# A change to a kernel

A Trainium2 kernel in Tile. Each change is traced through the code before it is run; then its result is given, and at the end why.

## The inputs

From the reference program:

~~~python
D_MODEL = 1024
BATCH = 1
SEQ = 2048
DEPTH = 1
DEC_BATCH = 1
DEC_SEQ = 512
PAST_LEN = 128
D_MIX = D_MODEL
D_RWKV = D_MIX // 2
D_ATTN = D_MIX - D_RWKV
RWKV_HEAD = 64
N_RWKV_HEADS = D_RWKV // RWKV_HEAD
ATTN_HEAD = 64
N_ATTN_HEADS = D_ATTN // ATTN_HEAD
DECAY_LORA = 64
ICLR_LORA = 64
RWKV_COLS = 4 * D_RWKV + DECAY_LORA + ICLR_LORA
ATTN_COLS = 4 * D_ATTN
D_IN = RWKV_COLS + ATTN_COLS
N_DIR = 2
GRID_W = 64
NA_ROWS = 8
NA_COLS = 16
RMS_EPS = 1e-6
LNX_EPS = 64e-5
kernel_name = 'hybrid_rwkv7_natten2d_encoder'
_first_inputs = setup_inputs
_narrow_inputs = setup_inputs
~~~

The reference program's inputs, by name, type and shape:

~~~text
x_prompt: float32 [1, 2048, 1024]
x_sample: float32 [1, 512, 1024]
norm_g: float32 [1, 1024]
w_in: float32 [1, 1024, 4224]
shift_mu: float32 [1, 2176]
w0: float32 [1, 2, 512]
w_up: float32 [1, 2, 64, 512]
a0: float32 [1, 2, 512]
a_up: float32 [1, 2, 64, 512]
k_k: float32 [1, 512]
k_a: float32 [1, 512]
r_k: float32 [1, 8, 64]
lnx_g: float32 [1, 512]
lnx_b: float32 [1, 512]
q_norm_g: float32 [1, 64]
k_norm_g: float32 [1, 64]
rpb: float32 [1, 8, 15, 31]
w_out: float32 [1, 1024, 1024]
~~~

## The kernel

This version passes the check below. Parts that the changes do not touch are left out, as marked.

~~~python
import numpy as np
import concourse.bass as bass
import concourse.bass_isa as bass_isa
import concourse.tile as tile
from concourse import mybir
F32 = mybir.dt.float32
F32R = mybir.dt.float32r
F16 = mybir.dt.float16
I32 = mybir.dt.int32
AF = mybir.ActivationFunctionType
ALU = mybir.AluOpType
AX = mybir.AxisListType
PSUM = bass.MemoryType.PSUM
DRAM = bass.MemoryType.DRAM
NTOK = 2560
NTILE = 20
HALF_C = 0.5 * float(np.exp(-0.5))
LN_2_14 = float(14.0 * np.log(2.0))
NEG = -1.0e30
IN_NAMES = [
    "x", "wr", "wa", "wo", "ng", "mu", "up", "w0", "a0", "kk", "ka", "rk", "lg", "lb", "gq", "gk",
    "b_top", "b_mid", "b_bot", "b_smp", "ident", "mask", "sgn", "smask", "blk",
]
def tile_order():
    t = np.arange(NTOK).reshape(5, 8, 4, 16).transpose(0, 2, 1, 3)
    return t.reshape(-1)
def score_masks():
    s = np.arange(64)[:, None]
    t = np.arange(64)[None, :]
    before = (s < t).astype(np.float32)
    upto = {0: (s <= t).astype(np.float32), 1: ((63 - s) >= t).astype(np.float32)}
    out = np.zeros((2, 128, 128), np.float32)
    for d in range(2):
        out[d, :64, :64] = before
        out[d, :64, 64:] = -upto[d]
        out[d, 64:, :64] = before
        out[d, 64:, 64:] = upto[d]
    return np.ascontiguousarray(out.transpose(1, 0, 2))
# ... lines 39 to 43 left out
    for name, (r0, k0, nr, rows) in kinds.items():
        per = []
        for ct in range(4):
# ... lines 47 to 60 left out
def layouts(inp):
# ... lines 62 to 66 left out
        for part in (1, 0, 2, 3):
# ... lines 68 to 73 left out
    res = {
# ... lines 75 to 81 left out
        "gq": np.tile(a["q_norm_g"][0], 2)[:, None], "gk": np.tile(a["k_norm_g"][0], 2)[:, None],
# ... lines 83 to 85 left out
        "smask": np.tile(np.concatenate([np.zeros(1), np.ones(64)]).astype(np.float32), (128, 8)),
# ... lines 87 to 91 left out
    def __init__(self, buf, steps, arr, dt):
        self.buf, self.steps, self.arr, self.dt = buf, steps, arr, dt
    @property
    def shape(self):
        return self.arr.shape
    def __getitem__(self, idx):
        return Ref(self.buf, self.steps + (lambda a: a[idx],), self.arr[idx], self.dt)
    def first_partition(self):
        return (self.arr.ctypes.data - self.buf.arr.ctypes.data) // self.buf.arr.strides[0]
    def rearrange(self, pat, **sizes):
        return Ref(self.buf, self.steps + (lambda a: a.rearrange(pat, **sizes),), view_rearrange(self.arr, pat, sizes),
                   self.dt)
    def to_broadcast(self, shape):
        shape = list(shape)
        return Ref(self.buf, self.steps + (lambda a: a.to_broadcast(shape),), np.broadcast_to(self.arr, shape), self.dt)
    def bitcast(self, dt):
        return Ref(self.buf, self.steps + (lambda a: a.bitcast(dt),), self.arr, dt)
    def real(self):
        a = self.buf.real()[:]
        for f in self.steps:
            a = f(a)
        return a
# ... lines 114 to 141 left out
    def __init__(self, make, shape, dt, psum, prior):
        super().__init__(self, (), np.empty(shape, np.dtype("V%d" % mybir.dt.size(dt))), dt)
        self.make, self.psum, self.prior, self.tile = make, psum, prior, None
        self.wrote, self.read, self.before, self.closed = [], [], [], False
    def real(self):
        if self.tile is None:
            self.tile = self.make()
        return self.tile
class Plan:
    ENGINES = ("tensor", "vector", "scalar", "gpsimd", "sync")
    NOTICE = {"tensor": {"tensor": 0.0, "vector": 0.2, "scalar": 0.2, "gpsimd": 0.2, "sync": 0.19},
# ... lines 153 to 156 left out
    def __init__(self, tc):
        self.tc, self.ops, self.boost = tc, [], 0
    def pool(self, bufs=1, **kw):
        return PlanPool(self, self.tc.alloc_tile_pool(bufs=bufs, **kw), kw.get("space") == PSUM, bufs)
    def engine(self, name):
        return PlanEngine(self, name)
    def add(self, eng, call, args, kw):
        out = kw["out"] if "out" in kw else args[0]
        writes = [a for a in (out, kw.get("accum_out")) if isinstance(a, Ref)]
# ... lines 166 to 194 left out
    def cost(eng, call, out, reads, kw):
# ... lines 196 to 214 left out
        return (0.068 + n * (0.00104 if two or psum else 0.00052) + (0.061 if n > 1 else 0) * pointers)
    def run(self):
        import heapq
        ops = self.ops
# ... lines 219 to 229 left out
        dma = 0.0
        def release(op):
            t = max([0.0] + [q.end + self.NOTICE[q.eng][op.eng] for q in op.deps if q.end is not None])
            heapq.heappush(future[op.eng], (t, op.prio, op.n, op))
# ... lines 234 to 238 left out
        while left:
# ... lines 240 to 248 left out
            if best is None:
                raise RuntimeError("the plan's buffers wait for each other")
            start, e = best
            queue = ready[e]
# ... lines 253 to 278 left out
class ArrayClock:
    WINDOW = 4096 / 1200.0
    def __init__(self):
        self.fast, self.window, self.work = False, 0, {}
    def advance(self, start):
        w = int(start / self.WINDOW)
        while self.window < w:
            busy = self.work.pop(self.window, 0.0) / self.WINDOW
            self.fast = busy >= (0.41 if self.fast else 0.77)
            self.window += 1
    def wants_full(self, start):
        self.advance(start)
        if not self.fast:
            return True
        left = (self.window + 1) * self.WINDOW - start
        return self.work.get(self.window, 0.0) + 0.45 * left < 0.43 * self.WINDOW
    def run(self, start, op):
        self.advance(start)
        if op.args[0].first_partition():
            return 0.055
        cost, rows = op.cost * (1 if self.fast else 2), op.args[1].shape[0]
        x, end = start, start + cost
        while x < end:
            w = int(x / self.WINDOW + 1e-9)
            y = min(end, (w + 1) * self.WINDOW)
            self.work[w] = self.work.get(w, 0.0) + (y - x) * rows / 128.0
            x = y if y > x else end
        return cost
def same(a, b):
    return a.shape == b.shape and a.strides == b.strides and a.ctypes.data == b.ctypes.data
def overlap(a, b):
    try:
        return np.shares_memory(a, b, max_work=300)
    except np.exceptions.TooHardError:
        return True
class Op:
    __slots__ = ("gid", "n", "eng", "call", "args", "kw", "cost", "prio", "deps", "users", "left", "start", "end",
                 "done")
    def __init__(self, n, eng, call, args, kw, cost, prio):
        self.n, self.eng, self.call, self.args, self.kw, self.cost, self.prio = n, eng, call, args, kw, cost, prio
        self.deps, self.users, self.left, self.end, self.done = set(), [], 0, None, False
    def full(self):
        return self.args[1].shape[0] == 128 and not self.args[0].first_partition()
    def bytes(self):
        return next(a.arr.nbytes for a in self.args if isinstance(a, Ref))
    def issue(self, nc):
        real = lambda a: a.real() if isinstance(a, Ref) else a
        getattr(getattr(nc, self.eng), self.call)(*[real(a) for a in self.args],
                                                  **{k: real(v) for k, v in self.kw.items()})
class PlanEngine:
    def __init__(self, plan, name):
        self.plan, self.name = plan, name
    def __getattr__(self, call):
        return lambda *args, **kw: self.plan.add(self.name, call, args, kw)
class PlanPool:
    def __init__(self, plan, pool, psum, bufs):
        self.plan, self.pool, self.psum, self.bufs, self.turns = plan, pool, psum, bufs, {}
    def tile(self, shape, dt, name, tag=None, bufs=None):
        tag, bufs = tag or name, bufs or self.bufs
        turn = self.turns.setdefault(tag, [])
        b = Buf(lambda: self.pool.tile(shape, dt, tag=tag, name=name, bufs=bufs), shape, dt, self.psum,
                turn[-bufs] if len(turn) >= bufs else None)
        turn.append(b)
        return b
    def release(self):
        self.pool.release()
def encoder_layer(tc, x, wr, wa, wo, ng, mu, up, w0, a0, kk, ka, rk, lg, lb, gq, gk,
                  b_top, b_mid, b_bot, b_smp, ident, mask, sgn, smask, blk, y):
    plan = Plan(tc)
    T, V, S, G, D = (plan.engine(e) for e in Plan.ENGINES)
    biases = [b_top, b_mid, b_mid, b_bot, b_smp]
    cst = plan.pool(name="cst", bufs=1)
    dr = plan.pool(name="dr", bufs=1, space=DRAM)
    ps = plan.pool(name="ps", bufs=2, space=PSUM)
    def bank(tag, n=512):
        return ps.tile([128, n], F32, tag=tag, name=tag)
    def const(src, shape, name):
        t = cst.tile(shape, F32, name=name)
        D.dma_start(t, src)
        return t
    idt = const(ident, [128, 128], "idt")
    ngt = const(ng, [128, 8], "ngt")
    mut = const(mu, [128, 17], "mut")
    ang = cst.tile([128, 8], F32, name="ang")
    V.scalar_tensor_tensor(out=ang, in0=ngt, scalar=-1.0, in1=ngt, op0=ALU.mult, op1=ALU.max)
    hmu = cst.tile([128, 17], F32, name="hmu")
    omu = cst.tile([128, 17], F32, name="omu")
    V.tensor_scalar(out=hmu, in0=mut, scalar1=0.5, scalar2=None, op0=ALU.mult)
    V.tensor_scalar(out=omu, in0=mut, scalar1=-1.0, scalar2=1.0, op0=ALU.mult, op1=ALU.add)
    def dram(shape, name, dt=F32):
        return dr.tile(shape, dt, name=name)
    zl = [dram([128, 512], f"zl{b}") for b in range(5)]
    zrk = [[dram([2, 128, 512], f"zrk{p}_{b}") for b in range(5)] for p in range(4)]
    zvg = [[dram([2, 128, 512], f"zvg{p}_{b}") for b in range(5)] for p in range(4)]
    vtok = [[dram([2, 512, 128], f"vtok{p}_{b}") for b in range(5)] for p in range(4)]
    ssd = [[dram([2, 8, 2, 64], f"ssd{p}_{b}") for b in range(5)] for p in range(4)]
    qtd = [[dram([128, 512], f"qtd{b}_{p}") for p in range(4)] for b in range(5)]
    vad = dram([NTOK, 512], "vad")
    sgd = [dram([4, 128, 512], f"sgd{b}") for b in range(5)]
    xd = [dram([2, 128, 8, 512], f"xd{b}", F16) for b in range(5)]
    mixd = [[dram([128, 128], f"mix{i}_{k}") for k in range(8)] for i in range(NTILE)]
    def rsqrt(pool, v, n, tag):
        r = pool.tile([128, n], F32, tag="rsr" + tag, name="rsq_r")
        t = pool.tile([128, n], F32, tag="rst" + tag, name="rsq_t")
        V.tensor_scalar(out=r[:].bitcast(I32), in0=v[:].bitcast(I32), scalar1=1, scalar2=-1,
                        op0=ALU.logical_shift_right, op1=ALU.bitwise_xor)
        V.tensor_scalar(out=r[:].bitcast(I32), in0=r[:].bitcast(I32), scalar1=0x5F3759E0, scalar2=None, op0=ALU.add)
        for _ in range(4):
            V.tensor_tensor(out=t, in0=r, in1=r, op=ALU.mult)
            V.tensor_tensor(out=t, in0=t, in1=v, op=ALU.mult)
            V.tensor_scalar(out=t, in0=t, scalar1=-0.5, scalar2=1.5, op0=ALU.mult, op1=ALU.add)
            V.tensor_tensor(out=r, in0=r, in1=t, op=ALU.mult)
        return r
    def natural(ap):
        return ap.rearrange("p (r t c) -> p t r c", t=4, c=16)
    def tiled(ap):
        return ap.rearrange("p (t r c) -> p t r c", t=4, c=16)
    def wprep(pool, src, n, tag, stage=2, keep=2):
        w = pool.tile([128, 8, n], F32, tag=tag + "w", name="w_" + tag, bufs=stage)
        D.dma_start(w, src)
        am = pool.tile([128, 8], F32, tag=tag + "am", name="am")
        V.tensor_reduce(out=am, in_=w, op=ALU.max, axis=AX.X, apply_absolute_value=True)
        V.tensor_tensor(out=am, in0=am, in1=ang, op=ALU.mult)
        m1 = pool.tile([128, 4], F32, tag=tag + "m", name="m1", bufs=keep + 1)
        V.tensor_reduce(out=m1[:, 0:1], in_=am, op=ALU.max, axis=AX.X)
        G.partition_all_reduce(m1[:, 1:2], m1[:, 0:1], 128, bass_isa.ReduceOp.max)
        V.tensor_scalar(out=m1[:, 1:2], in0=m1[:, 1:2], scalar1=1e-20, scalar2=None, op0=ALU.max)
        V.reciprocal(m1[:, 2:3], m1[:, 1:2])
        gs = pool.tile([128, 8], F32, tag=tag + "gs", name="gs")
        V.tensor_scalar(out=gs, in0=ngt, scalar1=m1[:, 2:3], scalar2=2.0 ** 14, op0=ALU.mult, op1=ALU.mult)
        V.tensor_scalar(out=m1[:, 3:4], in0=m1[:, 1:2], scalar1=2.0 ** -24, scalar2=None, op0=ALU.mult)
        V.tensor_tensor(out=w, in0=w, in1=gs[:, :, None].to_broadcast([128, 8, n]), op=ALU.mult)
        hi = pool.tile([128, 8, n], F16, tag=tag + "h", name="hi_" + tag, bufs=keep)
        lo = pool.tile([128, 8, n], F16, tag=tag + "l", name="lo_" + tag, bufs=keep)
        S.copy(out=hi, in_=w)
        G.tensor_tensor(out=lo, in0=w, in1=hi, op=ALU.subtract)
        return hi, lo, m1
    xpool = plan.pool(name="xpool", bufs=1)
    xh = [xpool.tile([128, 8, 512], F16, name=f"xh{b}") for b in range(5)]
    xl = [xpool.tile([128, 8, 512], F16, name=f"xl{b}") for b in range(5)]
    apool = plan.pool(name="apool", bufs=1)
    kT = apool.tile([128, 4, NTOK], F32, name="kT")
    vsc = apool.tile([128, 2], F32, name="vsc")
    p1 = plan.pool(name="p1", bufs=2)
    if True:
        gqt = p1.tile([128, 1], F32, name="gqt", bufs=1)
        gkt = p1.tile([128, 1], F32, name="gkt", bufs=1)
        D.dma_start(gqt, gq)
        D.dma_start(gkt, gk)
        gq8 = p1.tile([128, 1], F32, name="gq8", bufs=1)
        V.tensor_scalar(out=gq8, in0=gqt, scalar1=0.125, scalar2=None, op0=ALU.mult)
        for b in range(5):
            xt = [None] * 4
            ss = p1.tile([128, 4], F32, tag="ss", name="ss")
            for j in range(4):
                xt[j] = p1.tile([128, 1024], F32, tag="xt", name="xt", bufs=4)
                D.dma_start(xt[j], x[4 * b + j])
                jk = p1.tile([128, 1024], F32, tag="jk", name="jk", bufs=1)
                S.activation(out=jk, in_=xt[j], func=AF.Square, accum_out=ss[:, j:j + 1])
            V.tensor_scalar(out=ss, in0=ss, scalar1=1.0 / 1024, scalar2=1e-6, op0=ALU.mult, op1=ALU.add)
            rs = rsqrt(p1, ss, 4, "x")
            V.tensor_scalar(out=rs, in0=rs, scalar1=1024.0, scalar2=None, op0=ALU.mult)
            for j in range(4):
                V.tensor_scalar(out=xt[j], in0=xt[j], scalar1=rs[:, j:j + 1], scalar2=None, op0=ALU.mult)
            for k in range(8):
                pt = bank("tr")
                for j in range(4):
                    T.transpose(pt[:, j * 128:(j + 1) * 128], xt[j][:, k * 128:(k + 1) * 128], idt)
                S.copy(out=xh[b][:, k], in_=pt)
                V.tensor_tensor(out=xl[b][:, k], in0=pt, in1=xh[b][:, k], op=ALU.subtract)
            D.dma_start(xd[b][0], xh[b])
            D.dma_start(xd[b][1], xl[b])
        for gi, kind, e in [(g, kd, e) for g, kd in ((1, "k"), (2, "v"), (0, "q"), (3, "g")) for e in range(2)]:
            hi, lo, m1 = wprep(p1, wa[gi, e], 256, "wa")
            if kind == "v":
                V.tensor_scalar(out=vsc[:, e:e + 1], in0=m1[:, 1:2], scalar1=2.0 ** -6, scalar2=None, op0=ALU.mult)
            if kind == "g":
                hs = p1.tile([128, 1], F32, tag="hs", name="hs")
                V.tensor_scalar(out=hs, in0=m1[:, 3:4], scalar1=0.5, scalar2=None, op0=ALU.mult)
            ec = slice(256 * e, 256 * e + 256)
            for b in range(5):
                if kind in "kq":
                    z = p1.tile([128, 4, 256], F32, tag="z", name="z", bufs=2)
                    ss = p1.tile([128, 16], F32, tag="ssq", name="ssq")
                for j in range(4):
                    pa = bank("acc", n=256)
                    n = 0
                    for wt, xx in ((lo, xh), (hi, xl), (hi, xh)):
                        for k in range(8):
                            T.matmul(pa, xx[b][:, k, j * 128:(j + 1) * 128], wt[:, k], start=n == 0, stop=n == 23)
                            n += 1
                    if kind in "kq":
                        S.activation(out=z[:, j], in_=pa, func=AF.Copy, scale=m1[:, 3:4])
                        sq = p1.tile([128, 256], F32, tag="sq", name="sq")
                        G.tensor_tensor(out=sq, in0=z[:, j], in1=z[:, j], op=ALU.mult)
                        V.tensor_reduce(out=ss[:, j * 4:j * 4 + 4], in_=sq[:].rearrange("p (h d) -> p h d", d=64),
                                        op=ALU.add, axis=AX.X)
                    elif kind == "v":
                        vt = p1.tile([128, 256], F32, tag="gz", name="vt", bufs=3)
                        S.activation(out=vt, in_=pa, func=AF.Copy, scale=2.0 ** -19)
                        dst = vad[b * 512:(b + 1) * 512, ec].rearrange("(r t c) e -> t r c e", t=4, c=16)
                        D.dma_start(dst[j], vt)
                    else:
                        gz = p1.tile([128, 256], F32, tag="gz", name="gz", bufs=3)
                        th = p1.tile([128, 256], F32, tag="sq", name="gth")
                        S.activation(out=gz, in_=pa, func=AF.Copy, scale=m1[:, 3:4])
                        S.activation(out=th, in_=pa, func=AF.Tanh, scale=hs)
                        V.scalar_tensor_tensor(out=gz, in0=th, scalar=1.0, in1=gz, op0=ALU.add, op1=ALU.mult)
                        D.dma_start(sgd[b][j][:, ec], gz)
                if kind in "kq":
                    V.tensor_scalar(out=ss, in0=ss, scalar1=1.0 / 64, scalar2=1e-6, op0=ALU.mult, op1=ALU.add)
                    rs = rsqrt(p1, ss, 16, "n")
                    zv = z[:].rearrange("p j (h d) -> p (j h) d", d=64)
                    V.tensor_tensor(out=zv, in0=zv, in1=rs[:, :, None].to_broadcast([128, 16, 64]), op=ALU.mult)
                    for p in range(2):
                        pt = bank("tr")
                        for j in range(4):
                            T.transpose(pt[:, j * 128:(j + 1) * 128], z[:, j, p * 128:(p + 1) * 128], idt)
                        if kind == "q":
                            qt = p1.tile([128, 512], F32, tag="qt", name="qt")
                            S.activation(out=qt, in_=pt, func=AF.Copy, scale=gq8)
                            D.dma_start(qtd[b][2 * e + p], qt)
                        else:
                            S.activation(out=natural(kT[:, 2 * e + p, b * 512:(b + 1) * 512]), in_=tiled(pt[:]),
                                         func=AF.Copy, scale=gkt)
    print("phase 1", plan.run())
    p1.release()
    kkt = cst.tile([128, 4], F32, name="kkt")
    D.dma_start(kkt, kk)
    bkt = cst.tile([128, 128], F32, name="bkt")
    D.dma_start(bkt, blk)
    pool_keep = [5]
    def rwkv_weights(pool, gi):
        hi, lo, m1 = wprep(pool, wr[gi], 128, "wr", 1, pool_keep[0])
        return {"gi": gi, "p": (gi - 1) // 4, "part": "krvg"[(gi - 1) % 4] if gi else "l", "hi": hi, "lo": lo, "m1": m1}
    def rwkv_block(pool, take, W, b, xhb, xlb):
        pa = take()
        n = 0
        for wt, xx in (("lo", xhb), ("hi", xlb), ("hi", xhb)):
            for k in range(8):
                T.matmul(pa, W[wt][:, k], xx[:, k], start=n == 0, stop=n == 23)
                n += 1
        ub = pool.tile([128, 514], F32, tag="ub", name="ub", bufs=6)
        S.activation(out=natural(ub[:, 1:513]), in_=tiled(pa[:]), func=AF.Copy, scale=W["m1"][:, 3:4])
        last = W.pop("last", None)
        if last is None:
            G.memset(ub[:, 0:1], 0.0)
        else:
            G.tensor_copy(ub[:, 0:1], last[:, 512:513])
            G.tensor_copy(last[:, 513:514], ub[:, 1:2])
            shifted(pool, take, W, b - 1, last)
        if b < 3:
            W["last"] = ub
        else:
            G.memset(ub[:, 513:514], 0.0)
            shifted(pool, take, W, b, ub)
    def shifted(pool, take, W, b, ub):
        gi, p, part = W["gi"], W["p"], W["part"]
        temp = lambda shape, name: pool.tile(shape, F32, tag="sm", name=name, bufs=4)
        sm = temp([128, 512], "sm")
        G.tensor_tensor(out=sm, in0=ub[:, 0:512], in1=ub[:, 2:514], op=ALU.add)
        z = temp([128, 512], "zz")
        S.activation(out=z, in_=ub[:, 1:513], func=AF.Copy, scale=omu[:, gi:gi + 1])
        V.scalar_tensor_tensor(out=z, in0=sm, scalar=hmu[:, gi:gi + 1], in1=z, op0=ALU.mult, op1=ALU.add)
        if part == "l":
            S.activation(out=z[0:64], in_=z[0:64], func=AF.Tanh)
            D.dma_start(zl[b], z)
        elif part == "k":
# ... lines 547 to 551 left out
            s2 = pool.tile([2, 2, 512], F32, tag="ssq2", name="s2", bufs=1)
            for d in range(2):
                dst = s2[:, d].rearrange("p (c s) -> p c s", s=64)
                V.tensor_copy(dst[:, :, ::-1] if d else dst, pq[0:2].rearrange("p (c s) -> p c s", s=64))
                D.dma_start(ssd[p][b][d].rearrange("c h t -> h c t"), dst)
        elif part == "r":
            D.dma_start(zrk[p][b][0], z)
        elif part == "v":
            D.dma_start(zvg[p][b][0], z)
            for d in range(2):
# ... lines 562 to 567 left out
                for j in range(4):
                    T.transpose(pt[:, j * 128:(j + 1) * 128], z[:, j * 128:(j + 1) * 128], idt)
                vt = temp([128, 4, 128], "vt2")
                S.copy(out=vt[:].rearrange("p j d -> p (j d)"), in_=pt)
                D.dma_start(vtok[p][b][d].rearrange("(j s) d -> s j d", s=128), vt)
        else:
            th = temp([128, 512], "gth2")
            S.activation(out=th, in_=z, func=AF.Tanh, scale=0.5)
            V.scalar_tensor_tensor(out=z, in0=th, scalar=1.0, in1=z, op0=ALU.add, op1=ALU.mult)
            D.dma_start(zvg[p][b][1], z)
    p2 = plan.pool(name="p2", bufs=2)
    p3 = plan.pool(name="p3", bufs=2)
    def attention():
        for ct in range(4):
            w0c = (0, 8, 24, 32)[ct]
            vb = {}
            def vblock(g):
                if g not in vb:
                    st = p3.tile([128, 512], F32, tag="vst", name="vst", bufs=1)
                    src = vad[g * 256:(g + 1) * 256].rearrange("(r c) e -> r c e", c=64)
                    D.dma_start(st, src[:, w0c:w0c + 32])
                    h = p3.tile([128, 512], F16, tag="vh", name="vh", bufs=5)
                    l = p3.tile([128, 512], F16, tag="vl", name="vl", bufs=5)
                    S.copy(out=h, in_=st)
                    G.tensor_tensor(out=l, in0=st, in1=h, op=ALU.subtract)
                    vb[g] = (h, l)
                return vb[g]
            for rb in range(5):
                g0, ng_ = ((0, 3), (1, 4), (3, 4), (5, 3), (8, 2))[rb]
                nk = ng_ * 128
                blocks = [vblock(g0 + i) for i in range(ng_)]
                qt = p3.tile([128, 4, 128], F32, tag="qt", name="aqt")
                for p in range(4):
                    D.dma_start(qt[:, p], qtd[rb][p][:, ct * 128:(ct + 1) * 128])
                sg = p3.tile([128, 512], F32, tag="sg", name="asg", bufs=1)
                D.dma_start(sg, sgd[rb][ct])
                po = bank("o")
                sums = p3.tile([128, 8], F32, tag="sums", name="sums")
                for h in range(8):
                    l0, hp = (h % 2) * 64, h // 2
                    sc = bank("sc")
                    keys = kT[l0:l0 + 64, hp, g0 * 256:(g0 + ng_) * 256].rearrange("p (r c) -> p r c", c=64)
                    T.matmul(sc[:, 0:nk], qt[l0:l0 + 64, hp], keys[:, :, w0c:w0c + 32], start=True, stop=True)
                    bt = p3.tile([128, 512], F32, tag="bt", name="bt", bufs=3)
                    D.dma_start(bt[:, 0:nk], biases[rb][ct, h])
                    m = p3.tile([128, 2], F32, tag="m", name="m", bufs=4)
                    V.tensor_tensor_reduce(out=bt[:, 0:nk], in0=sc[:, 0:nk], in1=bt[:, 0:nk], scale=1.0, scalar=-3e38,
                                           op0=ALU.add, op1=ALU.max, accum_out=m[:, 0:1])
                    V.tensor_scalar(out=m[:, 1:2], in0=m[:, 0:1], scalar1=-1.0, scalar2=LN_2_14,
                                    op0=ALU.mult, op1=ALU.add)
                    pe = p3.tile([128, 512], F32, tag="pe", name="pe")
                    S.activation(out=pe[:, 0:nk], in_=bt[:, 0:nk], func=AF.Exp, bias=m[:, 1:2],
                                 accum_out=sums[:, h:h + 1])
                    pt = bank("tr")
                    for i in range(ng_):
                        T.transpose(pt[:, i * 128:(i + 1) * 128], pe[:, i * 128:(i + 1) * 128], idt)
                    ph = p3.tile([128, 512], F16, tag="ph", name="ph")
                    pl = p3.tile([128, 512], F16, tag="pl", name="pl")
                    S.copy(out=ph[:, 0:nk], in_=pt[:, 0:nk])
                    V.tensor_tensor(out=pl[:, 0:nk], in0=pt[:, 0:nk], in1=ph[:, 0:nk], op=ALU.subtract)
                    n = 0
                    for i in range(ng_):
                        vh, vl = blocks[i]
                        cs = slice(i * 128, (i + 1) * 128)
                        for pp, vv in ((pl, vh), (ph, vl), (ph, vh)):
                            T.matmul(po[:, h * 64:(h + 1) * 64], pp[:, cs], vv[:, h * 64:(h + 1) * 64],
                                     start=n == 0, stop=n == 3 * ng_ - 1)
                            n += 1
                V.reciprocal(sums, sums)
                for e in range(2):
                    V.tensor_scalar(out=sums[:, 4 * e:4 * e + 4], in0=sums[:, 4 * e:4 * e + 4], scalar1=vsc[:, e:e + 1],
                                    scalar2=None, op0=ALU.mult)
                o = p3.tile([128, 512], F32, tag="o", name="ao")
                V.tensor_tensor(out=o[:].rearrange("p (h d) -> p h d", d=64),
                                in0=po[:].rearrange("p (h d) -> p h d", d=64),
                                in1=sums[:, :, None].to_broadcast([128, 8, 64]), op=ALU.mult)
                G.tensor_tensor(out=o, in0=o, in1=sg, op=ALU.mult)
                pt = bank("tr")
                for i in range(4):
                    T.transpose(pt[:, i * 128:(i + 1) * 128], o[:, i * 128:(i + 1) * 128], idt)
                mx = p3.tile([128, 4, 128], F32, tag="o", name="amx")
                S.copy(out=mx[:].rearrange("p i q -> p (i q)"), in_=pt)
                for i in range(4):
                    D.dma_start(mixd[4 * rb + ct][4 + i], mx[:, i])
    attention()
    Ws = [rwkv_weights(p2, gi) for gi in range(5)]
    for b in (4, 0, 1, 2, 3):
        for W in Ws:
            rwkv_block(p2, lambda: bank("acc"), W, b, xh[b], xl[b])
    print("phase 2", plan.run())
    p3.release()
    p2.release()
    apool.release()
    xpool.release()
    ps.release()
    ps3 = plan.pool(name="ps3", bufs=2, space=PSUM)
    c3 = plan.pool(name="c3", bufs=1)
    NJ, NAK, RK, NY = 4, 1, 2, 3
    p4 = plan.pool(name="p4", bufs=2)
    def bank3(tag="acc"):
        return ps3.tile([128, 512], F32, tag=tag, name="b_" + tag, bufs={"z": 2, "u": 2, "acc": 2, "inv": 1, "in": 1}[tag])
    def const3(src, shape, name):
        t = c3.tile(shape, F32, name=name)
        D.dma_start(t, src)
        return t
    w0t = const3(w0, [128, 8], "w0t")
# ... lines 674 to 682 left out
        V.tensor_scalar(out=t, in0=t, scalar1=0.5, scalar2=None, op0=ALU.mult)
    oka = c3.tile([128, 4], F32, name="oka")
    V.tensor_scalar(out=oka, in0=kat, scalar1=-1.0, scalar2=1.0, op0=ALU.mult, op1=ALU.add)
    rkb = c3.tile([128, 4, 128], F32, name="rkb")
    for p in range(4):
        V.tensor_scalar(out=rkb[:, p], in0=bkt, scalar1=rkt[:, p:p + 1], scalar2=None, op0=ALU.mult)
    s2s = []
    for i in range(2):
        t = c3.tile([128, 8, 65], F32, name=f"s2_{i}")
        G.memset(t[:, :, 0:1], 0.0)
        s2s.append(t)
    sts = [[], []]
    for d in range(2):
        for i in range(3):
            t = c3.tile([128, 128], F32, name=f"st{d}_{i}")
            G.memset(t, 0.0)
            sts[d].append(t)
    turn = [0, 0]
    bd = [[dram([2, 128, 512], f"bd{p}_{b}") for b in range(5)] for p in range(4)]
    yd = [[dram([128, 512], f"yd{p}_{b}") for b in range(5)] for p in range(4)]
    steps = []
    for p in range(4):
        steps.append((p, (4, 4)))
        for i in range(4):
            steps.append((p, (i, 3 - i)))
    cnt = [0]
    ydone, state = set(), {}
    chunks = lambda ap: ap.rearrange("p (c s) -> p c s", s=64)
    def prep(p, d, b):
        J = {"p": p, "d": d, "b": b, "first": b in ((0, 4), (3, 4))[d]}
        rt = p4.tile([128, 8, 64], F32, tag="rt", name="rt", bufs=RK)
        kt = p4.tile([128, 8, 64], F32, tag="kt", name="kt", bufs=RK)
        upt = p4.tile([128, 128], F32, tag="upt", name="upt")
        D.dma_start(upt, up[:, d, p * 128:(p + 1) * 128])
        lw = p4.tile([128, 512], F32, tag="lw", name="lw", bufs=1)
# ... lines 718 to 720 left out
        i = 4 * d + p
        pw = bank3()
        T.matmul(pw, upt[0:64], lw[0:64], start=True, stop=True)
        s2 = s2s[cnt[0] % 2]
        cnt[0] += 1
        S.activation(out=s2[:, :, 1:65], in_=chunks(pw[:]), func=AF.Tanh, scale=0.5, bias=w0t[:, i:i + 1])
        pb = bank3()
        T.matmul(pb, upt[64:128], lw[64:128], start=True, stop=True)
        tha = p4.tile([128, 8, 64], F32, tag="tha", name="tha", bufs=1)
        S.activation(out=tha, in_=chunks(pb[:]), func=AF.Tanh, scale=0.5, bias=a0t[:, i:i + 1])
        V.tensor_scalar(out=s2[:, :, 1:65], in0=s2[:, :, 1:65], scalar1=1.0, scalar2=None, op0=ALU.add)
        Em = p4.tile([128, 8, 65], F32, tag="Em", name="Em", bufs=1)
        flat = Em[:].rearrange("p c s -> p (c s)")
        V.tensor_tensor_scan(flat, smt, s2[:].rearrange("p c s -> p (c s)"), 0.0, ALU.mult, ALU.add)
        E = p4.tile([128, 8, 65], F32, tag="E", name="E", bufs=1)
        S.activation(out=E[:].rearrange("p c s -> p (c s)"), in_=flat, func=AF.Exp, scale=HALF_C)
        S.activation(out=flat, in_=flat, func=AF.Exp, scale=-HALF_C)
        J["g"] = gt = p4.tile([128, 8], F32, tag="gt", name="gt", bufs=6)
        G.tensor_copy(gt, Em[:, :, 64])
        J["QR"] = QR = p4.tile([128, 8, 2, 64], F32, tag="QR", name="QR", bufs=NJ)
        AK = p4.tile([128, 8, 2, 64], F32, tag="AK", name="AK", bufs=NAK)
        K = AK[:, :, 1, ::-1] if d else AK[:, :, 1]
        S.activation(out=QR[:, :, 0], in_=kt[:, :, ::-1] if d else kt, func=AF.Copy, scale=kkt[:, p:p + 1])
        V.scalar_tensor_tensor(out=AK[:, :, 0], in0=tha[:, :, ::-1] if d else tha, scalar=1.0, in1=QR[:, :, 0],
                               op0=ALU.add, op1=ALU.mult)
        S.activation(out=tha, in_=tha, func=AF.Identity, scale=kat[:, p:p + 1], bias=oka[:, p:p + 1])
# ... lines 747 to 758 left out
        J["SC"] = SC = p4.tile([128, 8, 2, 128], F32, tag="SC", name="SC", bufs=NJ)
        both = lambda ap: ap.rearrange("p a s -> p (a s)")
# ... lines 761 to 769 left out
        J["AT"] = AT = p4.tile([128, 8, 128], F32, tag="AT", name="AT", bufs=NJ)
# ... lines 771 to 776 left out
    def inverse(jobs):
        p = jobs[0]["p"]
        ad = dr.tile([64, 1024], F32, tag="ad", name="ad", bufs=2)
        units = lambda ap: ap.rearrange("p c h t -> p (c h) t")
# ... lines 781 to 785 left out
        mt = p4.tile([64, 32, 32], F32, tag="mt", name="mt", bufs=1)
        D.dma_start(mt[:].rearrange("p s t -> p (s t)"), ad)
        rs = p4.tile([64, 32], F32, tag="rs", name="rs")
        for d, J in enumerate(jobs):
            D.dma_start(rs[32 * d:32 * d + 32], ssd[p][J["b"]][d].rearrange("c h (k t) -> (c h k) t", t=32))
        V.tensor_scalar(out=rs, in0=rs, scalar1=1e-24, scalar2=2.0, op0=ALU.max, op1=ALU.mult)
        V.reciprocal(rs, rs)
        nrs = p4.tile([64, 32], F32, tag="nrs", name="nrs")
        V.tensor_scalar(out=nrs, in0=rs, scalar1=-1.0, scalar2=None, op0=ALU.mult)
        X = p4.tile([64, 32, 32], F32, tag="X", name="X", bufs=1)
        tmp = p4.tile([64, 256], F32, tag="tmp", name="tmp", bufs=1)
# ... lines 797 to 807 left out
        td = dr.tile([2, 64, 1024], F32, tag="td", name="td", bufs=2)
        D.dma_start(td[0], X[:].rearrange("p s t -> p (s t)"))
        D.dma_start(td[1], mt[:].rearrange("p s t -> p (s t)"))
        for d, J in enumerate(jobs):
            SC = J["SC"]
            SU = units(SC[:])
# ... lines 814 to 817 left out
            t11 = p4.tile([32, 16, 32], F32, tag="t11", name="t11", bufs=1)
            D.dma_start(t11, t_[0])
            bs = p4.tile([64, 16, 32], F32, tag="bs", name="bs", bufs=1)
# ... lines 821 to 828 left out
            J["UV"] = UV = p4.tile([128, 8, 128], F32, tag="UV", name="UV", bufs=4)
            D.dma_start(UV[64:128], vtok[p][J["b"]][d].rearrange("(c s) d -> s c d", s=64))
    def next_state(d):
        turn[d] = (turn[d] + 1) % 3
        return sts[d][turn[d]]
    def chain_chunk(J, c, yt):
# ... lines 835 to 851 left out
        zs = p4.tile([64, 128], F32, tag=f"zs{d}", name="zs")
        S.copy(out=zs, in_=pz[0:64, 0:128])
        for h in range(2):
            l0 = 64 * h
            T.matmul(pu[0:64, l0:l0 + 64], SC[0:64, c, h, 0:64], zs[:, l0:l0 + 64], start=True, stop=True)
        S.copy(out=UV[0:64, c], in_=pu[0:64, 0:128])
        for h in range(2):
            l0 = 64 * h
            T.matmul(pu[l0:l0 + 64, 128:192], AT[:, c, l0:l0 + 64], UV[:, c, l0:l0 + 64], start=True, stop=True)
        S1 = next_state(d)
        scale = not (d == 1 and last_of_job)
        for l, q in halves:
            src = pu[l, 128:192]
            if S0 is None:
                if scale:
                    V.tensor_scalar(out=S1[l, q], in0=src, scalar1=gt[l, gcol:gcol + 1], scalar2=None, op0=ALU.mult)
                else:
                    V.tensor_copy(S1[l, q], src)
            elif scale:
                junk = p4.tile([128, 1], F32, tag="junk", name="junk", bufs=4)
                V.tensor_tensor_reduce(out=S1[l, q], in0=src, in1=S0[l, q], scale=gt[l, gcol:gcol + 1], scalar=0.0,
                                       op0=ALU.add, op1=ALU.max, accum_out=junk[l])
            else:
                V.tensor_tensor(out=S1[l, q], in0=src, in1=S0[l, q], op=ALU.add)
        state[d] = S1
        for h in range(2):
# ... lines 878 to 880 left out
        r0, y0 = 64 * (c % 2), (c // 2) * 128
        S.copy(out=yt[r0:r0 + 64, y0:y0 + 128], in_=pz[64:128, 0:128])
    def finish_job(J, t):
        p, b = J["p"], J["b"]
        if (p, b) not in ydone:
            ydone.add((p, b))
            D.dma_start(yd[p][b], t)
            return
        y1 = p4.tile([128, 512], F32, tag="fy", name="fy", bufs=1)
        D.dma_start(y1, yd[p][b])
        G.tensor_tensor(out=t, in0=t, in1=y1, op=ALU.add)
        t3 = t[:].rearrange("p (g e) -> p g e", e=64)
        mean = p4.tile([128, 8], F32, tag="mean", name="mean")
        V.tensor_reduce(out=mean, in_=t3, op=ALU.add, axis=AX.X)
        V.tensor_scalar(out=mean, in0=mean, scalar1=1.0 / 64, scalar2=None, op0=ALU.mult)
        G.tensor_tensor(out=t3, in0=t3, in1=mean[:, :, None].to_broadcast([128, 8, 64]), op=ALU.subtract)
        sq = y1
        S.activation(out=sq, in_=t, func=AF.Square)
        var = p4.tile([128, 8], F32, tag="var", name="var")
        V.tensor_reduce(out=var, in_=sq[:].rearrange("p (g e) -> p g e", e=64), op=ALU.add, axis=AX.X)
        V.tensor_scalar(out=var, in0=var, scalar1=1.0 / 64, scalar2=64e-5, op0=ALU.mult, op1=ALU.add)
        rs = rsqrt(p4, var, 8, "f")
        G.tensor_tensor(out=t3, in0=t3, in1=rs[:, :, None].to_broadcast([128, 8, 64]), op=ALU.mult)
        vt = p4.tile([128, 512], F32, tag="fv", name="fv", bufs=1)
        gt = p4.tile([128, 512], F32, tag="fg", name="fg", bufs=1)
        D.dma_start(vt, zvg[p][b][0])
        D.dma_start(gt, zvg[p][b][1])
        pb = bank3("inv")
        rd = p4.tile([128, 2, 512], F32, tag="rd", name="rd", bufs=1)
        D.dma_start(rd, bd[p][b].rearrange("d p s -> p d s"))
        V.tensor_tensor(out=rd[:, 0], in0=rd[:, 0], in1=rd[:, 1], op=ALU.add)
        T.matmul(pb, rkb[:, p], rd[:, 0], start=True, stop=True)
        V.tensor_tensor(out=vt, in0=pb, in1=vt, op=ALU.mult)
        pt = bank3("inv")
        for j in range(4):
            T.transpose(pt[:, j * 128:(j + 1) * 128], t[:, j * 128:(j + 1) * 128], idt)
        yn = sq
        S.activation(out=yn, in_=pt, func=AF.Identity, scale=lgt[:, p:p + 1], bias=lbt[:, p:p + 1])
        G.tensor_tensor(out=yn, in0=yn, in1=vt, op=ALU.add)
        G.tensor_tensor(out=tiled(vt[:]), in0=natural(yn[:]), in1=natural(gt[:]), op=ALU.mult)
        for j in range(4):
            D.dma_start(mixd[4 * b + j][p], vt[:, j * 128:(j + 1) * 128])
    N = len(steps)
    J = {}
    def do_prep(n):
        if n < N:
            p, bs = steps[n]
            J[n] = [prep(p, d, bs[d]) for d in range(2)]
    def do_inverse(n):
        if n < N:
            inverse(J[n])
    pool_keep[0] = 4
    feeds = [(p, b) for p in range(1, 4) for b in (4, 0, 1, 2, 3)]
    Wp = {}
    def feed(n):
        if n >= len(feeds):
            return
        p, b = feeds[n]
        if p not in Wp:
            Wp[p] = [rwkv_weights(p4, 1 + 4 * p + j) for j in range(4)]
        xx = p4.tile([128, 2, 8, 512], F16, tag="xx", name="xx", bufs=1)
        D.dma_start(xx[:, 0], xd[b][0])
        D.dma_start(xx[:, 1], xd[b][1])
        for W in Wp[p]:
            rwkv_block(p4, lambda: bank3("in"), W, b, xx[:, 0], xx[:, 1])
    do_prep(0)
    do_inverse(0)
    feed(0)
    do_prep(1)
    for n in range(N):
        plan.boost = 3000
        ys = [p4.tile([128, 512], F32, tag="yt", name="yt", bufs=NY) for _ in range(2)]
        for c in range(8):
            chain_chunk(J[n][0], c, ys[0])
            chain_chunk(J[n][1], 7 - c, ys[1])
        plan.boost = 0
        for d in range(2):
            finish_job(J[n][d], ys[d])
        do_inverse(n + 1)
        do_prep(n + 2)
        feed(n + 1)
    print("phase 3", plan.run())
    p4.release()
    c3.release()
    ps3.release()
    ps5 = plan.pool(name="ps5", bufs=4, space=PSUM)
    p5 = plan.pool(name="p5", bufs=2)
    woh = p5.tile([128, 8, 1024], F32R, name="woh", bufs=1)
    wol = p5.tile([128, 8, 1024], F32R, name="wol", bufs=1)
    for k in range(8):
        w = p5.tile([128, 1024], F32, tag="wst", name="wst", bufs=3)
        D.dma_start(w, wo[:, k])
        S.copy(out=woh[:, k], in_=w)
        V.tensor_tensor(out=wol[:, k], in0=w, in1=woh[:, k].bitcast(F32), op=ALU.subtract)
    for i in range(NTILE):
        xt = p5.tile([128, 1024], F32, tag="xr", name="xr", bufs=3)
        D.dma_start(xt, x[i])
        m = p5.tile([128, 8, 128], F32, tag="mm", name="mm", bufs=3)
        for k in range(8):
            D.dma_start(m[:, k], mixd[i][k])
        mh = p5.tile([128, 8, 128], F32R, tag="mh", name="mh")
        ml = p5.tile([128, 8, 128], F32R, tag="ml", name="ml")
        S.copy(out=mh, in_=m)
        V.tensor_tensor(out=ml, in0=m, in1=mh[:].bitcast(F32), op=ALU.subtract)
        for n in range(2):
            pa = ps5.tile([128, 512], F32, tag="out", name="out")
            q = 0
            for a_, w_ in ((ml, woh), (mh, wol), (mh, woh)):
                for k in range(8):
                    T.matmul(pa, a_[:, k], w_[:, k, n * 512:(n + 1) * 512], start=q == 0, stop=q == 23)
                    q += 1
            V.tensor_tensor(out=xt[:, n * 512:(n + 1) * 512], in0=pa, in1=xt[:, n * 512:(n + 1) * 512], op=ALU.add)
        D.dma_start(y[i], xt)
    print("phase 4", plan.run())
    p5.release()
    ps5.release()
    for pool in (dr, cst):
        pool.release()
def kernel(**inputs):
    import concourse.bacc as bacc
    from concourse.bass_utils import run_bass_kernel_spmd
    host = layouts(inputs)
    nc = bacc.Bacc("TRN2", target_bir_lowering=False, num_devices=1)
    arrays, args = {}, []
    for name in IN_NAMES:
        arrays[f"in_{name}_dram"] = host[name]
        args.append(nc.dram_tensor(f"in_{name}_dram", host[name].shape, mybir.dt.from_np(host[name].dtype),
                                   kind="ExternalInput").ap())
    args.append(nc.dram_tensor("out_0_dram", (NTILE, 128, 1024), F32, kind="ExternalOutput").ap())
    with tile.TileContext(nc) as tc:
        encoder_layer(tc, *args)
    r = run_bass_kernel_spmd(nc, [arrays], core_ids=[0])
    got = np.asarray(r.results[0]["out_0_dram"]).reshape(NTOK, 1024)
    out = np.empty_like(got)
    out[tile_order()] = got
    return out[None, :2048], out[None, 2048:]
~~~

## The check

Each version is built for the chip and then run in the instruction-level simulator with its race detector on. The run must end, and the outputs must be finite and agree with the reference within bounds. A version can fail by a data race, a semaphore race, a deadlock, NaN or inf, wrong values, a read of memory that it has not written, or a refusal by the build. The simulator fills memory that was never written with NaN and refuses most reads of bytes that still belong to an earlier tile. Tile gives a tile its slot at its first write; tiles of one tag take their slots in the order in which the code first writes them, while other ready work may be reordered; a deadlock over slots is found when the kernel is built. The race detector takes semaphore waits and drains, with what follows from them, as order. Queue order serves between TensorE's matmuls and transposes, except in the row-tile case below; on another engine it does not order a compute instruction's write after an earlier compute instruction's read, whatever the distance. It also counts as data races, when nothing orders them, two engines on one PSUM bank and 32-partition quadrant, reads included; two matmuls from different row tiles of one tiling mode into one bank and quadrant; and two Pool instructions in which different Q7 cores both read or both write the same 16 partitions, the cores being counted from each operand's start partition. A wait on an engine's compute instruction covers its earlier compute instructions. Most reads of SBUF or PSUM bytes last written under another tensor's name are refused, padding included.

## Change 1, to the kernel above

~~~diff
--- before.py
+++ after.py
@@ -376,7 +376,8 @@
     vad = dram([NTOK, 512], "vad")
     sgd = [dram([4, 128, 512], f"sgd{b}") for b in range(5)]
     xd = [dram([2, 128, 8, 512], f"xd{b}", F16) for b in range(5)]
-    mixd = [[dram([128, 128], f"mix{i}_{k}") for k in range(8)] for i in range(NTILE)]
+    mixd = [dram([4, 128, 8, 128], f"mix{b}") for b in range(5)]
+    part = [dram([128, 1024], f"part{i}") for i in range(16)]
     def rsqrt(pool, v, n, tag):
         r = pool.tile([128, n], F32, tag="rsr" + tag, name="rsq_r")
         t = pool.tile([128, n], F32, tag="rst" + tag, name="rsq_t")
@@ -516,7 +517,7 @@
         n = 0
         for wt, xx in (("lo", xhb), ("hi", xlb), ("hi", xhb)):
             for k in range(8):
-                T.matmul(pa, W[wt][:, k], xx[:, k], start=n == 0, stop=n == 23)
+                T.matmul(pa, W[wt][:, k], xx[k], start=n == 0, stop=n == 23)
                 n += 1
         ub = pool.tile([128, 514], F32, tag="ub", name="ub", bufs=6)
         S.activation(out=natural(ub[:, 1:513]), in_=tiled(pa[:]), func=AF.Copy, scale=W["m1"][:, 3:4])
@@ -647,13 +648,13 @@
                     T.transpose(pt[:, i * 128:(i + 1) * 128], o[:, i * 128:(i + 1) * 128], idt)
                 mx = p3.tile([128, 4, 128], F32, tag="o", name="amx")
                 S.copy(out=mx[:].rearrange("p i q -> p (i q)"), in_=pt)
-                for i in range(4):
-                    D.dma_start(mixd[4 * rb + ct][4 + i], mx[:, i])
+                D.dma_start(mixd[rb][ct][:, 3:7], mx)
     attention()
     Ws = [rwkv_weights(p2, gi) for gi in range(5)]
     for b in (4, 0, 1, 2, 3):
         for W in Ws:
-            rwkv_block(p2, lambda: bank("acc"), W, b, xh[b], xl[b])
+            rwkv_block(p2, lambda: bank("acc"), W, b, [xh[b][:, k] for k in range(8)],
+                       [xl[b][:, k] for k in range(8)])
     print("phase 2", plan.run())
     p3.release()
     p2.release()
@@ -918,8 +919,7 @@
         S.activation(out=yn, in_=pt, func=AF.Identity, scale=lgt[:, p:p + 1], bias=lbt[:, p:p + 1])
         G.tensor_tensor(out=yn, in0=yn, in1=vt, op=ALU.add)
         G.tensor_tensor(out=tiled(vt[:]), in0=natural(yn[:]), in1=natural(gt[:]), op=ALU.mult)
-        for j in range(4):
-            D.dma_start(mixd[4 * b + j][p], vt[:, j * 128:(j + 1) * 128])
+        D.dma_start(mixd[b][:, :, 7 if p == 3 else p].rearrange("j c t -> c j t"), vt[:].rearrange("c (j t) -> c j t", t=128))
     N = len(steps)
     J = {}
     def do_prep(n):
@@ -938,11 +938,63 @@
         p, b = feeds[n]
         if p not in Wp:
             Wp[p] = [rwkv_weights(p4, 1 + 4 * p + j) for j in range(4)]
-        xx = p4.tile([128, 2, 8, 512], F16, tag="xx", name="xx", bufs=1)
-        D.dma_start(xx[:, 0], xd[b][0])
-        D.dma_start(xx[:, 1], xd[b][1])
+        xx = []
+        for i in range(2):
+            for k in (0, 4):
+                t = p4.tile([128, 4, 512], F16, tag="xx", name="xx", bufs=4)
+                D.dma_start(t, xd[b][i][:, k:k + 4])
+                xx.append(t)
         for W in Wp[p]:
-            rwkv_block(p4, lambda: bank3("in"), W, b, xx[:, 0], xx[:, 1])
+            rwkv_block(p4, lambda: bank3("in"), W, b, [xx[k // 4][:, k % 4] for k in range(8)],
+                       [xx[2 + k // 4][:, k % 4] for k in range(8)])
+    def out_weights(ks, e):
+        slots = [("wrh", 4)] * 4 + [("wrl", 4)] * 4 + [("ub", 6)] * 6
+        ws = {}
+        for k in ks:
+            w = p4.tile([128, 512], F32, tag="sm", name="wst", bufs=4)
+            D.dma_start(w, wo[:, (0, 1, 2, 4, 5, 6, 7, 3)[k], e * 512:(e + 1) * 512])
+            if k == 7 and len(ks) > 1:
+                both = p4.tile([128, 2, 512], F32R, tag="wrw", name="wo3", bufs=1)
+                hi, lo = both[:, 0], both[:, 1]
+            else:
+                hi, lo = (p4.tile([128, 512], F32R, tag=t, name="wo_" + t, bufs=n)[:]
+                          for t, n in (slots.pop(0), slots.pop(0)))
+            S.copy(out=hi, in_=w)
+            V.tensor_tensor(out=lo, in0=w, in1=hi.bitcast(F32), op=ALU.subtract)
+            ws[k] = (hi, lo)
+        return ws
+    def out_tile(i, ks, ws, src, dst):
+        k0, k1 = min(ks), max(ks) + 1
+        m, mh, ml = (p4.tile([128, 8, 128], t, tag="xx", name=nm, bufs=4)[:, k0:k1]
+                     for t, nm in ((F32, "mm"), (F32R, "mh"), (F32R, "ml")))
+        D.dma_start(m, mixd[i // 4][i % 4][:, k0:k1])
+        S.copy(out=mh, in_=m)
+        V.tensor_tensor(out=ml, in0=m, in1=mh.bitcast(F32), op=ALU.subtract)
+        for e, w in ws.items():
+            ec = slice(e * 512, e * 512 + 512)
+            xt = p4.tile([128, 512], F32, tag="sm", name="xr", bufs=4)
+            D.dma_start(xt, src[:, ec])
+            pa = bank3("in")
+            n = 0
+            for a_, w_ in ((ml, 0), (mh, 1), (mh, 0)):
+                for k in ks:
+                    T.matmul(pa, a_[:, k - k0], w[k][w_], start=n == 0, stop=n == 3 * len(ks) - 1)
+                    n += 1
+            V.tensor_tensor(out=xt, in0=pa, in1=xt, op=ALU.add)
+            D.dma_start(dst[:, ec], xt)
+    units = [(e, i) for e in range(2) for i in ([*range(16), 16, 17, 18, 19] if e == 0 else [16, 17, 18, 19, *range(16)])]
+    ow = {}
+    def out_ahead(count):
+        for _ in range(count):
+            if not units:
+                return
+            e, i = units.pop(0)
+            if e not in ow:
+                ow[e] = out_weights(list(range(8)), e)
+            if i < 16:
+                out_tile(i, list(range(7)), {e: ow[e]}, x[i], part[i])
+            else:
+                out_tile(i, list(range(8)), {e: ow[e]}, x[i], y[i])
     do_prep(0)
     do_inverse(0)
     feed(0)
@@ -959,41 +1011,17 @@
         do_inverse(n + 1)
         do_prep(n + 2)
         feed(n + 1)
+        if n >= 14:
+            out_ahead(7)
+    out_ahead(len(units))
+    last = {0: out_weights([7], 0), 1: ow[1]}
+    for b in (1, 2, 0, 3):
+        for i in range(4 * b, 4 * b + 4):
+            out_tile(i, [7], last, part[i], y[i])
     print("phase 3", plan.run())
     p4.release()
     c3.release()
     ps3.release()
-    ps5 = plan.pool(name="ps5", bufs=4, space=PSUM)
-    p5 = plan.pool(name="p5", bufs=2)
-    woh = p5.tile([128, 8, 1024], F32R, name="woh", bufs=1)
-    wol = p5.tile([128, 8, 1024], F32R, name="wol", bufs=1)
-    for k in range(8):
-        w = p5.tile([128, 1024], F32, tag="wst", name="wst", bufs=3)
-        D.dma_start(w, wo[:, k])
-        S.copy(out=woh[:, k], in_=w)
-        V.tensor_tensor(out=wol[:, k], in0=w, in1=woh[:, k].bitcast(F32), op=ALU.subtract)
-    for i in range(NTILE):
-        xt = p5.tile([128, 1024], F32, tag="xr", name="xr", bufs=3)
-        D.dma_start(xt, x[i])
-        m = p5.tile([128, 8, 128], F32, tag="mm", name="mm", bufs=3)
-        for k in range(8):
-            D.dma_start(m[:, k], mixd[i][k])
-        mh = p5.tile([128, 8, 128], F32R, tag="mh", name="mh")
-        ml = p5.tile([128, 8, 128], F32R, tag="ml", name="ml")
-        S.copy(out=mh, in_=m)
-        V.tensor_tensor(out=ml, in0=m, in1=mh[:].bitcast(F32), op=ALU.subtract)
-        for n in range(2):
-            pa = ps5.tile([128, 512], F32, tag="out", name="out")
-            q = 0
-            for a_, w_ in ((ml, woh), (mh, wol), (mh, woh)):
-                for k in range(8):
-                    T.matmul(pa, a_[:, k], w_[:, k, n * 512:(n + 1) * 512], start=q == 0, stop=q == 23)
-                    q += 1
-            V.tensor_tensor(out=xt[:, n * 512:(n + 1) * 512], in0=pa, in1=xt[:, n * 512:(n + 1) * 512], op=ALU.add)
-        D.dma_start(y[i], xt)
-    print("phase 4", plan.run())
-    p5.release()
-    ps5.release()
     for pool in (dr, cst):
         pool.release()
 def kernel(**inputs):
~~~

### Trace

1. The diff by hunk.
 - DRAM: `mixd` becomes five tiles `[4, 128, 8, 128]`; `part` is sixteen `[128, 1024]` tiles.
 - `rwkv_block`: the moving operand becomes `xx[k]`, so callers pass lists of eight operands.
 - Attention: one DMA into slots 3 to 6 of `mixd[rb][ct]`. The phase 2 call passes lists.
 - `finish_job`: one rearranged DMA into slot p, or 7 for p = 3.
 - `feed`: four `[128, 4, 512]` F16 tiles, tag `xx`, bufs 4.
 - New `out_weights`, `out_tile`, `units`, `out_ahead`, on tags `wrh`, `wrl`, `ub`, `wrw`, `sm`, `xx` and PSUM tag `in`.
 - The main loop calls `out_ahead(7)` from n = 14, and a tail adds slot 7. Phase 4 with `ps5` and `p5` is removed.

2. Do slots and weight rows agree? Previously k 0 to 3 was RWKV and 4 to 7 attention, since attention wrote `4 + i`. Slots 0, 1, 2 now hold p 0, 1, 2; slots 3 to 6 hold attention 0 to 3; slot 7 holds p = 3. The weight index `(0, 1, 2, 4, 5, 6, 7, 3)[k]` gives wo rows 0, 1, 2, then 4 to 7, then 3. The pairing is exact in all eight places.

3. Shapes of the moved DMAs. `mixd[rb][ct][:, 3:7]` is `[128, 4, 128]`, and `mx` has that shape; old tile number 4·rb + ct matches `mixd[i // 4][i % 4]`. In `finish_job`, `mixd[b][:, :, s]` is `[4, 128, 128]`, rearranged to c, j, t as `[128, 4, 128]`; `vt` viewed with t = 128 is the same, and its dim 0 remains the partition. The Trainium skill's DMA page warns of SBUF patterns whose later dims step partitions; here j steps 128 elements inside a row. Runs of t are contiguous.

4. Operands of `rwkv_block`. In `feed` the append order is (i=0,k=0), (0,4), (1,0), (1,4). For k = 5 the high part reads `xx[1][:, 1]`, feature chunk 5; the low part `xx[2 + 1][:, 1]`, chunk 5 of `xd[b][1]`. For k = 0 and 7 the indices are `xx[0][:, 0]` and `xx[1][:, 3]`. Each is `[128, 512]`. Four tiles of 4·512·2 = 4096 bytes make 16 KiB, as the old single tile did. Phase 2 lists slice `xh[b][:, k]`, as before.

5. Is `mixd` written before it is read? Steps are n = 5p for (4, 4), then 5p+1+i for (i, 3-i), N = 20. For p = 2: n = 10 is (4,4), 13 finishes blocks 2 and 1, 14 finishes 3 and 0. `finish_job` at n = 14 stands ahead of `out_ahead(7)`, so tiles 0 to 6 read slots 0:7 after their writers. n = 15 takes tiles 7 to 13. n = 16 takes 14 to 19 with e = 0 and then (1, 16). Tiles 16 to 19 read all eight slots of block 4, whose slot 7 was written at n = 15, where both directions run. Seven calls over n = 14 to 19 make 42, at least the 40 units, so `out_ahead(len(units))` has none left. The tail reads slot 7 of blocks 1, 2, 0, 3, finished at n = 18 and 19. No read precedes its writer in the recorded order.

6. `part`: tiles 0 to 15 write columns 0:512 with e = 0 and 512:1024 with e = 1, all before the tail. The tail reads the same halves and writes `y[i]`. Tiles 16 to 19 write both halves of `y[i]` directly. Thus every y tile is covered and x is added once. `part` is a pool tile whose accesses Tile tracks, so the DMA read waits for completion of the DMA write rather than relying on queue order, which the Trainium skill's DMA page says is insufficient.

7. Can `out_weights` exhaust its slot list? The list holds 4 + 4 + 6 = 14 entries; k 0 to 6 pops 14, and k = 7 uses `wrw`. Bytes: `wrh` and `wrl` tiles are 8·128·2 = 2048, equal to `[128, 512]` in four bytes; `ub` is 2056 and the new tile 2048; `wrw` is 4096, as is `[128, 2, 512]`. In phase 3 `pool_keep[0]` is 4, so `wrh` and `wrl` have bufs 4; `wrw` has 1. No slot grows.

8. Lifetimes of those slots. `feed(14)` runs at n = 13, and `feed(15)` returns at once, so `Wp[3]` is no longer used at n = 14. Its last block, b = 3, popped every `last`, so no `ub` is pending. `ow[1]` is made when (1, 16) is popped, after the last e = 0 unit. The tail's `out_weights([7], 0)` takes two `wrh` tiles, whose `bufs`-earlier tiles are hi and lo of `ow[1][0]`. Is that still needed? The tail uses `ks = [7]` only, so from `ow[1]` it reads entry 7, in `wrw`, which nothing replaces after e = 1. The eviction touches a dead pair.

9. Could `xx` deadlock? Each `out_tile` makes m, mh, ml in that order and writes them in that order. By allocation number, tile 1's m takes slot 3; its mh waits for tile 0's m, its ml for tile 0's mh; tile 2's m waits for tile 0's ml. All waited-for tiles have their last reader earlier in code, so waits point backward. `sm`: w is finished after the subtract and `xr` after its store. The PSUM tag `in` has one bank and each `pa` is read by the add before the next is requested. The lines of `run` and of `add` that impose this are left out in part; nothing printed creates a forward wait.

10. Partial tiles. For seven slots, m, mh, ml are `[:, 0:7]`; for the tail `[:, 7:8]`, and `a_[:, k - k0]` is index 0 there. DMA, copy and subtract write precisely the slice that matmul reads, so stale bytes in columns outside it are untouched.

11. Operands of the engines. Both matmul operands are F32R, output 512 fp32 is one 2 KiB bank, and counts run 0 to 20, 23 or 2 with `start` on the first and `stop` on 3·len−1. The Trainium skill's PSUM page demands the first flag on the first matmul; each group owns its bank. VectorE's add has only one PSUM input. The ScalarE copy and VectorE subtract are the former phase 4 forms. No Pool instruction is added.

12. Names: `units` is local in `inverse`, `part` local in `shifted`, `last` local in `rwkv_block`; the outer new bindings do not reach them. The removed phase 4 owned only its pools and no manual wait.

13. Weighing: the riskiest new access is the reuse of `wrh` in the tail beside `ow[1]`, closed by `out_tile(i, [7], last, part[i], y[i])`, which reads only entry 7. Next is the early read of slots 0:7 at n = 14, closed by the `finish_job` loop above it. No fault was found; the residual risk lies in hidden planner lines. The forecast is a pass.

Verdict before the run: it passes the check (chance of passing: 86 in 100).

### Result

The version passed the check.

## Why change 1 passed

A near version produced NaN or inf:

~~~text
NonfiniteError: mix0_6648 has 16384 nan elements, 12.5%
~~~

From that version to this one:

~~~diff
--- before.py
+++ after.py
@@ -649,5 +649,5 @@
                 mx = p3.tile([128, 4, 128], F32, tag="o", name="amx")
                 S.copy(out=mx[:].rearrange("p i q -> p (i q)"), in_=pt)
-                D.dma_start(mixd[rb][ct][:, 4:8], mx)
+                D.dma_start(mixd[rb][ct][:, 3:7], mx)
     attention()
     Ws = [rwkv_weights(p2, gi) for gi in range(5)]
@@ -920,5 +920,5 @@
         G.tensor_tensor(out=yn, in0=yn, in1=vt, op=ALU.add)
         G.tensor_tensor(out=tiled(vt[:]), in0=natural(yn[:]), in1=natural(gt[:]), op=ALU.mult)
-        D.dma_start(mixd[b][:, :, p].rearrange("j c t -> c j t"), vt[:].rearrange("c (j t) -> c j t", t=128))
+        D.dma_start(mixd[b][:, :, 7 if p == 3 else p].rearrange("j c t -> c j t"), vt[:].rearrange("c (j t) -> c j t", t=128))
     N = len(steps)
     J = {}
@@ -953,6 +953,6 @@
         for k in ks:
             w = p4.tile([128, 512], F32, tag="sm", name="wst", bufs=4)
-            D.dma_start(w, wo[:, k, e * 512:(e + 1) * 512])
-            if k == 3 and len(ks) > 1:
+            D.dma_start(w, wo[:, (0, 1, 2, 4, 5, 6, 7, 3)[k], e * 512:(e + 1) * 512])
+            if k == 7 and len(ks) > 1:
                 both = p4.tile([128, 2, 512], F32R, tag="wrw", name="wo3", bufs=1)
                 hi, lo = both[:, 0], both[:, 1]
@@ -991,7 +991,7 @@
             e, i = units.pop(0)
             if e not in ow:
-                ow[e] = out_weights([0, 1, 2, 4, 5, 6, 7, 3], e)
+                ow[e] = out_weights(list(range(8)), e)
             if i < 16:
-                out_tile(i, [0, 1, 2, 4, 5, 6, 7], {e: ow[e]}, x[i], part[i])
+                out_tile(i, list(range(7)), {e: ow[e]}, x[i], part[i])
             else:
                 out_tile(i, list(range(8)), {e: ow[e]}, x[i], y[i])
@@ -1015,8 +1015,8 @@
             out_ahead(7)
     out_ahead(len(units))
-    last = {0: out_weights([3], 0), 1: ow[1]}
+    last = {0: out_weights([7], 0), 1: ow[1]}
     for b in (1, 2, 0, 3):
         for i in range(4 * b, 4 * b + 4):
-            out_tile(i, [3], last, part[i], y[i])
+            out_tile(i, [7], last, part[i], y[i])
     print("phase 3", plan.run())
     p4.release()
~~~

It could most easily have broken in `out_tile`, which loads the whole range `k0, k1 = min(ks), max(ks) + 1` of a `mixd` tile, not only the slots in `ks`. At n = 14 to 16 the e = 0 units of tiles 0 to 15 run before p = 3 is finished for their blocks, so that range must not cover the p = 3 slot. The layout keeps this right: `7 if p == 3 else p` puts that slot last, attention fills `3:7`, and `out_tile(i, list(range(7)), ...)` gives exactly 0:7. The slots of p 0, 1, 2 and attention all have earlier writers; block 0 gets p = 2 at n = 14, in `finish_job` ahead of `out_ahead(7)`.

The near version had p = 3 in slot 3 and passed `[0, 1, 2, 4, 5, 6, 7]`. Min and max make 0:8, so the DMA also fetched slot 3, which block 0 gets only at n = 19. The message fits: one `[128, 8, 128]` read is 131072 elements, one slot is 128 × 128 = 16384, or 12.5%, in `mix0`. The first such read is likely tile 0. The rule comes from the code and the check: never-written memory is NaN. The weight permutation and the tail's `[7]` move with the slot.

On a chip. No chip run of this version is shown, and a pass in the simulator leaves that open.

The trace in hindsight. The forecast was right. Step 5 decided it, with step 10: seven-slot reads follow their writers, and m, mh, ml cover one contiguous slice. One false step: step 5, "Seven calls over n = 14 to 19 make 42"; there are six calls of seven units, and the total 42 against 40 units stands. Step 13 ranked the `wrh` reuse above the early 0:7 read; in the near version that early read was 0:8, and it broke there. Step 9 leaned on left-out lines of `run` and `add`; the pass settles that no deadlock arises there. Step 10 did not remark that the bounds come from min and max, so a gap in `ks` would be read as well.

To carry over. When a consumer is moved ahead of some producers and loads a min-to-max range of slots, check that every slot in that range, not only those it multiplies, has an earlier writer.
